# A change to a kernel

A Trainium2 kernel in Tile for eight cores. Each change is traced through the code before it is run; then its result is given, and at the end why.

## The inputs

From the reference program:

~~~python
D_MODEL = 2048
BATCH = 1
SEQ = 512
DEPTH = 1
CHUNK = 64
Q_BLOCK = 128
D_MIX = D_MODEL
FOX_WIDTH = D_MIX // 2
GLA_WIDTH = D_MIX - FOX_WIDTH
FOX_HEAD_DIM = 128
FOX_HEADS = FOX_WIDTH // FOX_HEAD_DIM
GLA_HEADS = 4
GLA_DV = GLA_WIDTH // GLA_HEADS
GLA_DK = GLA_DV // 2
GLA_KEY_WIDTH = GLA_HEADS * GLA_DK
GLA_GATE_RANK = 16
GLA_GATE_TEMP = 16.0
D_FF = 4 * D_MODEL
N_MOD = 6
EPS = 1e-6
IN_SIZES = (FOX_WIDTH, FOX_WIDTH, FOX_WIDTH, FOX_HEADS,
            GLA_KEY_WIDTH, GLA_KEY_WIDTH, GLA_WIDTH, GLA_GATE_RANK, GLA_WIDTH)
IN_OFFSETS = tuple(int(o) for o in np.cumsum(IN_SIZES)[:-1])
D_IN_PROJ = int(sum(IN_SIZES))
kernel_name = "hymba_fox_gla_sandwich_adaln_block"
_drawn_inputs = setup_float32
def setup_float32(seed: int = 0) -> dict:
    key = jax.random.key(0)
    ks = jax.random.split(key, 20)
    nrm = lambda k, shape, s: jax.random.normal(k, shape, jnp.float32) * s
    gain = lambda k, shape: 1.0 + nrm(k, shape, 0.02)
    L = DEPTH
    return {
        "x": nrm(ks[0], (BATCH, SEQ, D_MODEL), 1.0),
        "c": nrm(ks[1], (BATCH, D_MODEL), 1.0),
        "w_ada": nrm(ks[2], (L, D_MODEL, N_MOD * D_MODEL), 0.5 * D_MODEL ** -0.5),
        "b_ada": nrm(ks[3], (L, N_MOD * D_MODEL), 0.02),
        "g_pre_mix": gain(ks[4], (L, D_MODEL)),
        "g_post_mix": gain(ks[5], (L, D_MODEL)),
        "w_in": nrm(ks[6], (L, D_MODEL, D_IN_PROJ), D_MODEL ** -0.5),
        "b_fgate": 2.0 + nrm(ks[7], (L, FOX_HEADS), 0.1),
        "w_gla_a2": nrm(ks[8], (L, GLA_GATE_RANK, GLA_KEY_WIDTH), GLA_GATE_RANK ** -0.5),
        "b_gla_a2": nrm(ks[9], (L, GLA_KEY_WIDTH), 0.02),
        "g_fox_out": gain(ks[10], (L, FOX_HEADS, FOX_HEAD_DIM)),
        "g_gla_out": gain(ks[11], (L, GLA_HEADS, GLA_DV)),
        "w_out": nrm(ks[12], (L, D_MIX, D_MODEL), D_MIX ** -0.5),
        "g_pre_mlp": gain(ks[13], (L, D_MODEL)),
        "g_post_mlp": gain(ks[14], (L, D_MODEL)),
        "w_mlp_in": nrm(ks[15], (L, D_MODEL, D_FF), D_MODEL ** -0.5),
        "w_mlp_out": nrm(ks[16], (L, D_FF, D_MODEL), D_FF ** -0.5),
    }
def setup_float32(seed=0):
    import zlib
    import numpy as np
    out = dict(_drawn_inputs(seed))
    spreads = {}
    factors = {'g_pre_mix': 6.624,
     'g_post_mix': 21.421,
     'b_fgate': 6.149,
     'b_gla_a2': 8.0,
     'g_fox_out': 200.0,
     'g_gla_out': 70.855,
     'g_pre_mlp': 84.828,
     'g_post_mlp': 106.097}
    for name, (base, spread) in spreads.items():
        noise = np.random.default_rng([zlib.crc32(name.encode()), seed]).standard_normal(out[name].shape)
        drawn = base * np.exp(spread * noise) if base else spread * noise
        out[name] = __import__('jax').numpy.asarray(drawn.astype(out[name].dtype))
    for name, factor in factors.items():
        out[name] = (out[name] * factor).astype(out[name].dtype)
    return out
def setup_inputs():
    return {k: jnp.asarray(v).astype(jnp.bfloat16) for k, v in setup_float32(0).items()}
~~~

## The kernel

This version passes the check below. Parts that the changes do not touch are left out, as marked.

~~~python
import numpy as np
import ml_dtypes
import concourse.bass as bass
import concourse.tile as tile
from concourse import mybir
BF = mybir.dt.bfloat16
F16 = mybir.dt.float16
F32 = mybir.dt.float32
AF = mybir.ActivationFunctionType
ALU = mybir.AluOpType
GROUPS = [list(range(8))]
EPS = 1e-6
# ... lines 13 to 20 left out
def _consts():
# ... lines 22 to 27 left out
            bf[16 * r + t, 256 + t] = 1.0
            bf[16 * r + t, 288 + 16 + t] = 1.0
    f = np.zeros((128, 514), np.float32)
    f[:, 0:128] = (q[:, None] <= q[None, :])
    f[:, 128:256] = 1.0
# ... lines 33 to 44 stand in the diff
            pair[p, r] = float(p // 2 == r // 2)
    return bf.astype(ml_dtypes.bfloat16), f, o, pair
def kernel(tc: tile.TileContext, ins: dict, outs: list) -> None:
    nc = tc.nc
    out = outs[0]
# ... lines 50 to 54 left out
    pid = nc.partition_id()
# ... lines 56 to 58 left out
    from contextlib import ExitStack
    es = ExitStack()
    with es:
        pool = es.enter_context(tc.tile_pool(name="main", bufs=1))
        big = es.enter_context(tc.tile_pool(name="big", bufs=1))
        wk = es.enter_context(tc.tile_pool(name="wk", bufs=2))
        sm = es.enter_context(tc.tile_pool(name="sm", bufs=4))
        cm = es.enter_context(tc.tile_pool(name="cm", bufs=2))
        pfill = es.enter_context(tc.tile_pool(name="pfill", bufs=3, space=bass.MemoryType.PSUM))
        pat = es.enter_context(tc.tile_pool(name="pat", bufs=5, space=bass.MemoryType.PSUM))
        es.enter_context(tc.manual_schedule(engines={ET.SP, ET.PE}))
        def big_tile(kb, shape, name):
            return big.tile(shape, BF, name=name, offset=1024 * kb)
        def psum_fill(shape, dt=F32):
            return pfill.tile(shape, dt, name="ps_fill", tag="ps_fill")
        def psum_at(shape, dt=F32):
            return pat.tile(shape, dt, name="ps_at", tag="ps_at")
        chain = []
        streams = iter(range(1, 40))
        def ld(dst, src_, depth=4, after=None):
            ins_ = nc.sync.dma_start(out=dst, in_=src_).ins
            if after is not None:
                tc.add_manual_dep(ins_, after.name, SYNC, reason="leave the queues to the exchange")
            if len(chain) >= depth:
                tc.add_manual_dep(ins_, chain[-depth].name, SYNC, reason="bounded load queue")
            chain.append(ins_)
        def rearr(ap, pat_, **kw):
            return ap.rearrange(pat_, **kw)
        t_cb = pool.tile([128, 320], BF, name="t_cb")
        t_cf = pool.tile([128, 514], F32, name="t_cf")
        t_oh = pool.tile([36, 132], F16, name="t_oh")
        crow = pool.tile([128, 2], BF, name="crow")
        gpre_r = pool.tile([16, 128], BF, name="gpre_r")
        bada = ins["b_ada"][0].rearrange("(m j c) -> j m c", m=6, j=4)
        padaA = cm.tile([36, 2, 512], F16, name="padaA", tag="ag")
        g_id = pid // 2
        a2 = pool.tile([17, 128], BF, name="a2")
        gcol = pool.tile([128, 2], BF, name="gcol")
        fb = pool.tile([128, 1], BF, name="fb")
        pairm = pool.tile([8, 1], F32, name="pairm")
        x_res = pool.tile([128, 2, 512], BF, name="x_res")
        def ap_of(ap, dims, off=0):
            return bass.AP(ap.tensor, ap.offset + off, dims)
        sl = nc.scalar.dma_start
        with nc.allow_non_contiguous_dma(reason="parameter vectors"):
            nc.sync.dma_start(out=crow[:], in_=ins["c"][0:1, :].rearrange("o (k p) -> p (o k)", p=128))
            sl(out=t_oh[:], in_=d_co[:])
            sl(out=gpre_r[:], in_=ins["g_pre_mix"][0].rearrange("(k p) -> k p", p=128))
        nc.gpsimd.dma_start(out=padaA[32:36, :, :], in_=bada[:, 0:2, :])
# ... lines 108 to 119 stand in the diff
        load_ada(1)
        ld(x_t[0][:], xv[:, 0, :], depth=8)
        ld(x_t[1][:], xv[:, 1, :], depth=8)
        ident = t_cb[:, 0:128]
        ident16 = pool.tile([128, 128], F16, name="ident16")
        maskp = t_cb[:, 128:256]
        sel = [t_cb[:, 256:288], t_cb[:, 288:320]]
        triones = t_cf[:, 0:256]
        tri = t_cf[:, 0:128]
        onesf = t_cf[:, 128:256]
# ... lines 130 to 132 left out
        oh = t_oh[:, 0:4]
        eps_t = pool.tile([128, 1], F32, name="eps_t")
        nc.vector.memset(eps_t[:], EPS)
        ones16 = pool.tile([128, 128], F16, name="ones16")
        nc.vector.memset(ones16[:], 1.0)
        cf = pool.tile([128, 2], F32, name="cf")
        ce = pool.tile([128, 2], F32, name="ce")
        cact = pool.tile([128, 2, 32], BF, name="cact")
        nc.vector.memset(cact[:], 0.0)
        exp_c = nc.scalar.activation(ce[:], crow[:], AF.Exp, scale=-1.0)
        nc.vector.tensor_scalar(ce[:], ce[:], 1.0, None, ALU.add)
        nc.vector.reciprocal(cf[:], ce[:])
        with tc.issue_after(exp_c.ins), nc.allow_non_contiguous_dma(reason="parameter vectors"):
            sl(out=t_cb[:], in_=d_cb[:])
            sl(out=a2[0:16, :], in_=ins["w_gla_a2"][0][:, bass.ds(g_id * 128, 128)])
            sl(out=a2[16:17, :], in_=ins["b_gla_a2"][:, bass.ds(g_id * 128, 128)])
            sl(out=fb[:], in_=ins["b_fgate"][:, bass.ds(pid, 1)].to_broadcast([128, 1]))
            sl(out=gcol[:, 0:1], in_=ins["g_fox_out"][0, bass.ds(pid, 1), :].rearrange("o p -> p o"))
            sl(out=gcol[:, 1:2],
               in_=ins["g_gla_out"][0].rearrange("g (h p) -> (g h) p", h=2)[bass.ds(pid, 1), :].rearrange("o p -> p o"))
            sl(out=pairm[:], in_=d_pair[bass.ds(pid, 1), :].rearrange("o r -> r o"))
        nc.vector.tensor_tensor(cact[:, :, 0:1], crow[:].unsqueeze(2), cf[:].unsqueeze(2), ALU.mult)
        def ada_mod(m, dst):
            ps = psum_at([128, 512])
# ... lines 157 to 160 left out
            return nc.vector.tensor_copy(dst, ps[:]).ins
        def ada_gather(dst, src_):
            with tc.collective(replica_groups=GROUPS, shared_outs=[dst[0:32]], sems=1, stream=next(streams)) as cc:
                inc = cc.remote_dma_broadcast_einops(
                    dst[0:32], src_[0:128:32], remote_sem=cc.sems[0], repeat="R j m c -> S (R j) m c")
                cc.wait_inc(cc.sems[0], inc, acquire=[dst[0:32]])
# ... lines 167 to 170 left out
        w_in = ins["w_in"][0]
        wTG = big_tile(64, [128, 16, 272], "wTG")
        wTF = big_tile(0, [128, 16, 129], "wTF")
        wF = {n: big_tile(48 + 4 * i, [128, 16, 128], "w" + n) for i, n in enumerate(("gq", "fq", "fk", "gr"))}
        def load_cols(dst, off, width, **kw):
            ld(dst, w_in[:, bass.ds(off, width)].rearrange("(k p) c -> p k c", p=128), **kw)
        ld(t_cf[:], d_cf[:], depth=8)
        load_cols(wTG[:, :, 256:272], 5128, 16, depth=8)
        load_cols(wTG[:, :, 0:128], g_id * 128 + 3592, 128, after=last_mod)
        load_cols(wTG[:, :, 128:256], pid * 128 + 4104, 128)
        load_cols(wF["gq"][:], g_id * 128 + 3080, 128)
        with nc.allow_non_contiguous_dma(reason="forget gate column"):
            load_cols(wTF[:, :, 128:129], pid + 3072, 1)
# ... lines 184 to 198 stand in the diff
            nc.scalar.activation(tmp[:], ssq, AF.Ln, bias=eps_t[:], scale=1.0 / n)
            nc.scalar.activation(dst, tmp[:], AF.Exp, scale=-0.5)
        xn_of = {}
        def x_tile(c):
            ssq = sm.tile([128, 2], F32, name="ssq2")
            xn = wk.tile([128, 2048], F16, name="xn", tag="b4")
            junk = xn[:].bitcast(BF)
            nc.scalar.activation(junk[:, 0:1024], x_t[c][:, 0:1024], AF.Square, accum_out=ssq[:, 0:1])
            nc.vector.tensor_tensor_reduce(junk[:, 1024:2048], x_t[c][:, 1024:2048], x_t[c][:, 1024:2048], 1.0, 0.0,
                                           ALU.mult, ALU.add, ssq[:, 1:2])
            rs = sm.tile([128, 1], F32, name="rs")
            nc.vector.tensor_scalar(rs[:], ssq[:, 1:2], 1.0 / 2048, EPS, ALU.mult, ALU.add)
            nc.scalar.activation(rs[:], ssq[:, 0:1], AF.Ln, bias=rs[:], scale=1.0 / 2048)
            nc.scalar.activation(rs[:], rs[:], AF.Exp, scale=-0.5)
            nc.vector.tensor_scalar(xn[:], x_t[c][:], rs[:], None, ALU.mult)
            xn_of[c] = xn
        pg = psum_at([128, 16], BF)
# ... lines 216 to 221 left out
        x_tile(0)
        x_tile(1)
        done = {}
        active = []
        clock = [0.0]
        def start(name, gen, ready=0.0):
            active.append([name, gen, max(ready, 0.0), ()])
        def run(until=None):
            while active and (until is None or until not in done):
                t = clock[0]
                pick, soonest = None, None
                for u in active:
                    if any(n not in done for n in u[3]):
                        continue
                    r = max([u[2]] + [done[n] for n in u[3]])
                    if r <= t:
                        pick = u
                        break
                    if soonest is None or r < soonest:
                        soonest = r
                if pick is None:
                    assert soonest is not None, [u[0] for u in active]
                    clock[0] = soonest
                    continue
                pick[3] = ()
                try:
                    y = next(pick[1])
                    if y[0] == "at":
                        pick[2] = y[1]
                    elif y[0] == "need":
                        pick[2], pick[3] = 0.0, y[1]
                    else:
                        clock[0] += y[0]
                        pick[2] = clock[0] + y[1]
                except StopIteration:
                    done[pick[0]] = max(pick[2], clock[0])
                    active.remove(pick)
# ... lines 259 to 262 left out
        def scale_shift(pt, g, hf):
            for kk in range(4):
                k = 4 * g + kk
                g1, s1 = gs[:, k // 4, k % 4:k % 4 + 1], sh[:, k // 4, k % 4:k % 4 + 1]
                src_ = pt[:, kk].rearrange("p a b -> p (a b)")
                if k % 2 == 0:
                    nc.vector.tensor_scalar(xnT[hf][:, k, :], src_, g1, s1, ALU.mult, ALU.add)
                else:
                    nc.scalar.activation(xnT[hf][:, k, :], src_, AF.Identity, bias=s1, scale=g1)
        def mod_a():
            pts = [(psum_fill if g < 3 else psum_at)([128, 4, 2, 128], F16) for g in range(4)]
            for g in range(4):
                transposes(pts[g], g, 0, 0)
            pc = psum_at([128, 2, 4, 4])
# ... lines 277 to 279 left out
            nc.vector.scalar_tensor_tensor(gs[:], pc[:, 1].rearrange("p b j -> p j b"), 1.0, gpre_c[:], ALU.add, ALU.mult)
            nc.vector.tensor_copy(sh[:], pc[:, 0].rearrange("p b j -> p j b"))
            for g in range(4):
                transposes(pts[g], g, 0, 1)
            for g in range(4):
                scale_shift(pts[g], g, 0)
# ... lines 286 to 292 stand in the diff
                transposes(pt, g, 1, 1)
                scale_shift(pt, g, 1)
                yield (0.5, 0.2)
            yield (0.0, 0.8)
        fqT = pool.tile([128, 512], F32, name="fqT")
        fkT = pool.tile([128, 512], F32, name="fkT")
        gqT = pool.tile([128, 512], BF, name="gqT")
        fv = pool.tile([128, 4, 128], BF, name="fv")
        ffc = pool.tile([128, 4], F32, name="ffc")
        gkm = pool.tile([128, 2, 4, 128], BF, name="gkm")
        gv = pool.tile([128, 4, 128], BF, name="gv")
        ga_b = pool.tile([128, 4, 16], BF, name="ga_b")
        silT = pool.tile([128, 512], F32, name="silT")
# ... lines 306 to 312 stand in the diff
        def accumulate(ps, lhs, rhs, n):
            for k in range(16):
                nc.tensor.matmul(ps, lhs(k), rhs(k), start=(k == 0), stop=(k == 15))
                if k % 4 == 3 and k < 15:
                    yield (4 * n / 1950.0, 0.0)
        def tok(c, k):
            return xnT[c // 2][:, k, (c % 2) * 128:(c % 2) * 128 + 128]
        def proj_tg(c, at):
            yield ("need", ("mod%d" % (c // 2),))
            yield ("at", at)
            ps = psum_fill([128, 272])
            yield from accumulate(ps[:], lambda k: tok(c, k), lambda k: wTG[:, k, :], 272)
            nc.vector.tensor_copy(ga_b[:, c, :], ps[:, 256:272])
            for i in range(2):
                nc.scalar.mul(gkm[:, i, c, :], ps[:, 0:128], chunk_ind[:, i:i + 1])
            nc.vector.tensor_copy(gv[:, c, :], ps[:, 128:256])
            yield (0.56, 0.4)
        def proj_tf(c, at):
            yield ("need", ("mod%d" % (c // 2),))
            yield ("at", at)
            ps = psum_fill([128, 129])
            yield from accumulate(ps[:], lambda k: tok(c, k), lambda k: wTF[:, k, :], 129)
            nc.vector.tensor_copy(ffc[:, c:c + 1], ps[:, 128:129])
            nc.scalar.copy(fv[:, c, :], ps[:, 0:128])
            yield (0.27, 0.4)
        def proj_f(n, hf, at):
            yield ("need", ("mod%d" % hf,))
            yield ("at", at)
            ps = psum_fill([128, 256])
            yield from accumulate(ps[:], lambda k: wF[n][:, k, :], lambda k: xnT[hf][:, k, :], 256)
            tk = slice(256 * hf, 256 * hf + 256)
            if n == "gq":
                nc.scalar.mul(gqT[:, tk], ps[:], 128.0 ** -0.5)
            elif n == "fq":
                nc.scalar.mul(fqT[:, tk], ps[:], -(128.0 ** -0.5))
            elif n == "fk":
# ... lines 349 to 357 stand in the diff
            a = wk.tile(shape, F32, name=nm)
            nc.scalar.activation(a[:], z, AF.Abs)
            nc.scalar.activation(a[:], a[:], AF.Exp, scale=-1.0)
            nc.scalar.activation(a[:], a[:], AF.Ln, bias=1.0)
            nc.vector.scalar_tensor_tensor(dst, z, 0.0, a[:], ALU.min, ALU.subtract)
        gla_recv = pool.tile([8, 2, 256], F32, name="gla_recv")
        gla_row = pool.tile([1, 2, 256], F32, name="gla_row")
        def gla(hf):
            yield ("need", tuple("tg%d" % (2 * hf + i) for i in range(2)))
            pga = psum_at([16, 256], BF)
# ... lines 368 to 371 left out
            pz = psum_at([128, 256])
            for i in range(2):
                nc.tensor.matmul(pz[:, 128 * i:128 * i + 128], gaT[:, hf, 128 * i:128 * i + 128], a2[:], start=True, stop=True)
            la = wk.tile([128, 256], F32, name="la", bufs=1)
            log_sigmoid(la[:], pz[:], [128, 256], "lsg")
            yield (0.15, 2.1)
            pd = psum_at([128, 260])
# ... lines 379 to 381 left out
            dec = wk.tile([128, 260], F32, name="dec", bufs=1)
            nc.scalar.activation(dec[:], pd[:], AF.Exp, scale=1.0 / 16.0)
            kd = wk.tile([128, 2, 256], BF, name="kd", bufs=1)
            for i in range(2):
                nc.vector.tensor_tensor(kd[:, i, :], dec[:, 0:256],
                                        gkm[:, i, 2 * hf:2 * hf + 2, :].rearrange("p c k -> p (c k)"), ALU.mult)
            yield (0.6, 1.3)
            pu = psum_at([128, 4, 128])
# ... lines 390 to 392 left out
            for n in range(4):
                if hf == 0 and n == 0:
                    nc.vector.tensor_copy(stf[:, 0, :], pu[:, 0, :])
                else:
                    prev = stf[:, n - 1, :]  if n else stf[:, 3, :]
                    nc.vector.scalar_tensor_tensor(stf[:, n, :], prev, dec[:, 256 + n:257 + n], pu[:, n, :],
                                                   ALU.mult, ALU.add)
            st_b = wk.tile([128, 4, 128], BF, name="st_b", bufs=1)
            nc.scalar.copy(st_b[:], stf[:])
            yield (0.3, 2.2)
            yield ("need", ("gq%d" % hf,))
            po = psum_at([128, 256])
            for n in range(4):
                t0 = 256 * hf + 64 * n
# ... lines 407 to 413 stand in the diff
            nc.vector.tensor_copy(gla_row[:, hf, :], pr[:])
            with tc.collective(replica_groups=GROUPS, shared_outs=[gla_recv[:, hf, :]], sems=1, stream=next(streams)) as cc:
# ... lines 416 to 432 stand in the diff
            yield (0.0, 1.8)
            z = sm.tile([128, 2], F32, name="ffz")
            nc.vector.tensor_scalar(z[:], ffc[:, 2 * hf:2 * hf + 2], fb[:], None, ALU.add)
            log_sigmoid(lf[:, 2 * hf:2 * hf + 2], z[:], [128, 2], "lsf")
            lb = []
            for i in range(2):
                t = wk.tile([128, 128], F32, name=f"lfb{i}")
                nc.vector.tensor_scalar(t[:], onesf, lf[:, 2 * hf + i:2 * hf + i + 1], None, ALU.mult)
                lb.append(t)
            ps = psum_at([128, 256])
            nc.tensor.matmul(ps[:], lb[0][:], triones, start=True, stop=(False))
            nc.tensor.matmul(ps[:, 128:256], lb[1][:], tri, start=False, stop=(hf == 0))
            if hf == 0:
                nc.vector.tensor_tensor(lfb_sum[:], lb[0][:], lb[1][:], ALU.add)
            else:
                for i in range(2):
                    nc.tensor.matmul(ps[:, 128 * i:128 * i + 128], lfb_sum[:], onesf, start=False, stop=(i == 1))
            nc.vector.tensor_copy(cumb[:, 256 * hf:256 * hf + 256], ps[:])
            yield (0.8 + 0.5 * hf, 0.5)
        def fox(hf):
            yield ("need", ("cum%d" % hf, "fq%d" % hf, "fk%d" % hf))
            cs = (2 * hf, 2 * hf + 1)
            ps_, pTs = [], []
            for c in cs:
                n = 128 * (c + 1)
                ps = psum_at([128, 512])
                nc.tensor.matmul(ps[:, 0:n], fqT[:, 128 * c:128 * c + 128], fkT[:, 0:n], start=True, stop=False)
                nc.tensor.matmul(ps[:, n - 128:n], ident, maskp, start=False, stop=True)
                lg = wk.tile([128, 512], F32, name="lg", tag="f512", bufs=4)
                mn = sm.tile([128, 1], F32, name="mn")
                nc.vector.tensor_tensor_reduce(lg[:, 0:n], ps[:, 0:n], cumb[:, 0:n], 1.0, 3.0e38, ALU.add, ALU.min, mn[:])
                p = wk.tile([128, 512], F16, name="p")
                nc.scalar.activation(p[:, 0:n], lg[:, 0:n], AF.Exp, bias=mn[:], scale=-1.0)
# ... lines 466 to 468 left out
            for i, c in enumerate(cs):
                ppt = psum_at([128, 4, 128], F16)
                for kb in range(c + 1):
                    nc.tensor.transpose(ppt[:, kb, :], ps_[i][:, 128 * kb:128 * kb + 128], ident16[:])
                pT = wk.tile([128, 4, 128], F16, name="pT")
                nc.vector.tensor_copy(pT[:, 0:c + 1, :], ppt[:, 0:c + 1, :])
# ... lines 475 to 500 stand in the diff
        gg = pool.tile([128, 512], F32, name="gg")
        grow = big_tile(5, [128, 3, 512], "grow")
# ... lines 503 to 531 stand in the diff
                    nc.vector.scalar_tensor_tensor(dst[:], ps[:], 1.0, grow[:, 1, :], ALU.add, ALU.mult)
# ... lines 533 to 563 stand in the diff
            rs = sm.tile([128, 1], F32, name="rs")
            rstd_of(rs[:], pq[:], 2048)
            out_.append(rs)
        y_of = {}
# ... lines 568 to 579 stand in the diff
            yield ("need", ("mix%d" % hf, "ada"))
# ... lines 581 to 598 stand in the diff
            h2s = wk.tile([128, 512], BF, name="h2s")
            nc.scalar.copy(h2s[:], pt[:].rearrange("p a b -> p (a b)"))
            h2T = cm.tile([128, 8, 512], BF, name="h2T", tag="ag")
            with tc.collective(replica_groups=GROUPS, shared_outs=[h2T[:]], sems=1, stream=next(streams)) as cc:
                inc = cc.remote_dma_broadcast_einops(h2T[:], h2s[:], remote_sem=cc.sems[0], repeat="R p c -> S p R c")
                cc.wait_inc(cc.sems[0], inc, acquire=[h2T[:]])
            h2_of[hf] = h2T
            yield (0.3, 6.0)
        w1 = []
# ... lines 608 to 614 stand in the diff
                w1.append(t)
        def load_w2():
            w2v = ins["w_mlp_out"][0].rearrange("(k p) d -> p k d", p=128)
            for h in range(2):
                t = big_tile(32 + 16 * h, [128, 4, 2048], f"w2_{h}")
                for q in range(4):
                    ld(t[:, q, :], w2v[:, 4 * h + q, :], depth=2)
                w2.append(t)
        z_of = {}
# ... lines 624 to 636 stand in the diff
                ov = hid[:, f, :].rearrange("p (c R t) -> p R c t", R=8, c=2)
                r = wk.tile([128, 256], F32, name="relu")
                nc.scalar.activation(r[:], ps[:], AF.Relu)
                nc.vector.tensor_tensor(ov, r[:].rearrange("p (R c t) -> p R c t", R=8, c=2), rv, ALU.mult)
                yield (0.53, 0.0)
            yield (0.0, 0.9)
        def mlp_out(hf, at, hid):
            yield ("need", ("in%d" % hf,))
            yield ("at", at)
            for c in (0, 1):
                def mm(ps, j, c=c):
                    for f in range(8):
                        nc.tensor.matmul(ps[:], hid[:, f, 128 * c:128 * c + 128], w2[f // 4][:, f % 4, 512 * j:512 * j + 512],
# ... lines 650 to 703 stand in the diff
        start("tg2", proj_tg(2, 0.0))
        start("tg3", proj_tg(3, 0.0))
        start("gq1", proj_f("gq", 1, 0.0))
        start("tf2", proj_tf(2, 0.0))
        start("tf3", proj_tf(3, 0.0))
# ... lines 709 to 721 stand in the diff
        start("out1", mlp_out(1, 0.0, hids[1]))
        run()
~~~

## The check

Each version is built for the chip and then run in the instruction-level simulator with its race detector on. The run must end, and the outputs must be finite and agree with the reference within bounds. A version can fail by a data race, a semaphore race, a deadlock, NaN or inf, wrong values, a read of memory that it has not written, or a refusal by the build. The simulator fills memory that was never written with NaN and refuses most reads of bytes that still belong to an earlier tile. Tile gives a tile its slot at its first write; tiles of one tag take their slots in the order in which the code first writes them, while other ready work may be reordered; a deadlock over slots is found when the kernel is built. The race detector takes semaphore waits and drains, with what follows from them, as order. Queue order serves between TensorE's matmuls and transposes, except in the row-tile case below; on another engine it does not order a compute instruction's write after an earlier compute instruction's read, whatever the distance. It also counts as data races, when nothing orders them, two engines on one PSUM bank and 32-partition quadrant, reads included; two matmuls from different row tiles of one tiling mode into one bank and quadrant; and two Pool instructions in which different Q7 cores both read or both write the same 16 partitions, the cores being counted from each operand's start partition. A wait on an engine's compute instruction covers its earlier compute instructions. Most reads of SBUF or PSUM bytes last written under another tensor's name are refused, padding included.

## Change 1, to the kernel above

~~~diff
--- before.py
+++ after.py
@@ -33,12 +33,12 @@
     f[:, 256:384] = (q[:, None] // 64 == q[None, :] // 64) & (q[:, None] > q[None, :])
     f[:, 384] = (q < 64)
     f[:, 385] = (q >= 64)
-    f[:, 386:514] = (q[:, None] % 32 == q[None, :] % 32)
+    f[:, 386:514] = (q[:, None] % 16 == q[None, :] % 16) & (q[:, None] // 64 == q[None, :] // 64)
     o = np.zeros((36, 132), np.float32)
     for row in range(36):
         j = row % 4
         o[row, j] = 1.0
-        o[row, 4 + 32 * j:36 + 32 * j] = 1.0
+        o[row, 4:132] = (q // 16) % 4 == j
     pair = np.zeros((8, 8), np.float32)
     for p in range(8):
         for r in range(8):
@@ -108,12 +108,12 @@
         wada = ins["w_ada"][0].rearrange("(k p) n -> p k n", p=128)
         xv = ins["x"][0].rearrange("(c p) d -> p c d", p=128)
         ada_w = {}
-        ada_at = {0: 0, 1: 8, 2: 73, 3: 81, 4: 73, 5: 81}
+        ada_at = {0: 0, 1: 8, 2: 73, 3: 81, 4: 16, 5: 24}
         def load_ada(m):
             t = big_tile(ada_at[m], [128, 2, 2048], f"ada{m}")
             for q in range(2):
                 ld(t[:, :, q * 1024:(q + 1) * 1024], wada[:, :, m * 2048 + q * 1024:m * 2048 + (q + 1) * 1024],
-                   depth=8 if m < 2 else 3)
+                   depth=8 if m < 2 else 2)
             ada_w[m] = t
         x_t = [big_tile(16 + 4 * c, [128, 2048], f"x_t{c}") for c in range(4)]
         load_ada(0)
@@ -184,15 +184,12 @@
         load_cols(wTF[:, :, 0:128], pid * 128 + 2048, 128)
         load_cols(wF["fq"][:], pid * 128, 128)
         load_cols(wF["fk"][:], pid * 128 + 1024, 128)
-        ld(x_t[2][:], xv[:, 2, :])
-        ld(x_t[3][:], xv[:, 3, :])
-        load_cols(wF["gr"][:], pid * 128 + 5144, 128)
+        load_cols(wF["gr"][:], pid * 128 + 5144, 128, depth=3)
+        ld(x_t[2][:], xv[:, 2, :], depth=3)
+        ld(x_t[3][:], xv[:, 3, :], depth=3)
         wo = big_tile(8, [128, 2, 2048], "wo")
-        ld(wo[:, 0, :], ins["w_out"][0][bass.ds(pid * 128, 128), :])
-        ld(wo[:, 1, :], ins["w_out"][0][bass.ds(pid * 128 + 1024, 128), :])
-        pairB = pool.tile([8, 128], F32, name="pairB")
-        nc.vector.memset(pairB[:], 1.0)
-        nc.vector.tensor_scalar(pairB[:], pairB[:], pairm[:], None, ALU.mult)
+        ld(wo[:, 0, :], ins["w_out"][0][bass.ds(pid * 128, 128), :], depth=2)
+        ld(wo[:, 1, :], ins["w_out"][0][bass.ds(pid * 128 + 1024, 128), :], depth=2)
         xnT = [big_tile(32 + 8 * h, [128, 16, 256], f"xnT{h}") for h in range(2)]
         def rstd_of(dst, ssq, n):
             tmp = sm.tile([128, 1], F32, name="rs_tmp")
@@ -286,7 +283,10 @@
             clock[0] = 19.0
             yield (0.0, 0.0)
         def mod_b():
-            yield ("at", 41.0)
+            yield ("at", 41.5)
+            x_tile(2)
+            x_tile(3)
+            yield (0.0, 3.0)
             for g in range(4):
                 pt = psum_fill([128, 4, 2, 128], F16)
                 transposes(pt, g, 1, 0)
@@ -306,7 +306,8 @@
         lf = pool.tile([128, 4], F32, name="lf")
         cumb = pool.tile([128, 512], F32, name="cumb")
         catT = pool.tile([128, 2, 512], BF, name="catT")
-        o_gla = pool.tile([128, 2, 256], F32, name="o_gla")
+        rs_g = pool.tile([128, 4], F32, name="rs_g")
+        rs_f = pool.tile([128, 4], F32, name="rs_f")
         gaT = pool.tile([17, 2, 256], BF, name="gaT")
         nc.vector.memset(gaT[:], 1.0)
         stf = pool.tile([128, 4, 128], F32, name="stf")
@@ -349,9 +350,8 @@
                 nc.vector.tensor_copy(fkT[:, tk], ps[:])
             else:
                 e = wk.tile([128, 256], F32, name="sil_e")
-                nc.scalar.activation(e[:], ps[:], AF.Exp, scale=-1.0)
-                nc.vector.tensor_scalar(e[:], e[:], 1.0, None, ALU.add)
-                nc.vector.reciprocal(e[:], e[:])
+                log_sigmoid(e[:], ps[:], [128, 256], "lsg")
+                nc.scalar.activation(e[:], e[:], AF.Exp)
                 nc.vector.tensor_tensor(silT[:, tk], e[:], ps[:], ALU.mult)
             yield (0.53, 0.6)
         def log_sigmoid(dst, z, shape, nm):
@@ -407,7 +407,8 @@
                 nc.tensor.matmul(po[:, 64 * n:64 * n + 64], st_b[:, n, :], gqT[:, t0:t0 + 64], start=True, stop=True)
             sq = wk.tile([128, 256], F32, name="sq")
             nc.scalar.activation(sq[:], po[:], AF.Square)
-            nc.vector.tensor_copy(o_gla[:, hf, :], po[:])
+            og_ = wk.tile([128, 256], F32, name="rs256")
+            nc.vector.tensor_scalar(og_[:], po[:], gcol[:, 1:2], None, ALU.mult)
             yield (0.25, 0.6)
             pr = psum_at([1, 256])
             nc.tensor.matmul(pr[:], onesf[:, 0:1], sq[:], start=True, stop=True)
@@ -416,17 +417,20 @@
                 inc = cc.remote_dma_broadcast_einops(
                     gla_recv[:, hf, :], gla_row[:, hf, :], remote_sem=cc.sems[0], repeat="R o c -> S (R o) c")
                 cc.wait_inc(cc.sems[0], inc, acquire=[gla_recv[:, hf, :]])
-            yield (0.5, 6.0)
+            yield (0.5, 0.0)
             yield ("need", ("gr%d" % hf,))
-            tk = slice(256 * hf, 256 * hf + 256)
-            pq = psum_at([128, 256])
-            nc.tensor.matmul(pq[:], pairB[:], gla_recv[:, hf, :], start=True, stop=True)
-            rs = wk.tile([128, 256], F32, name="rs256")
-            nc.scalar.activation(rs[:], pq[:], AF.Ln, bias=eps_t[:], scale=1.0 / 256.0)
-            nc.scalar.activation(rs[:], rs[:], AF.Exp, scale=-0.5)
-            nc.vector.scalar_tensor_tensor(rs[:], o_gla[:, hf, :], gcol[:, 1:2], rs[:], ALU.mult, ALU.mult)
-            nc.vector.tensor_tensor(catT[:, 1, tk], rs[:], silT[:, tk], ALU.mult)
-            yield (0.6, 2.0)
+            nc.vector.tensor_tensor(catT[:, 1, 256 * hf:256 * hf + 256], og_[:], silT[:, 256 * hf:256 * hf + 256], ALU.mult)
+            yield (0.0, 0.6)
+        def gla_rs(hf):
+            yield ("need", ("gla%d" % hf,))
+            yield (0.0, 6.0)
+            pq = psum_at([128, 2])
+            for i in range(2):
+                nc.tensor.matmul(pq[:, i:i + 1], gla_recv[:, hf, 128 * i:128 * i + 128], pairm[:], start=True, stop=True)
+            tmp = sm.tile([128, 2], F32, name="rs2")
+            nc.scalar.activation(tmp[:], pq[:], AF.Ln, bias=eps_t[:], scale=1.0 / 256.0)
+            nc.scalar.activation(rs_g[:, 2 * hf:2 * hf + 2], tmp[:], AF.Exp, scale=-0.5)
+            yield (0.1, 0.5)
         lfb_sum = pool.tile([128, 128], F32, name="lfb_sum")
         def fox_cum(hf):
             yield ("need", tuple("tf%d" % (2 * hf + i) for i in range(2)))
@@ -475,26 +479,25 @@
                 pTs.append(pT)
                 yield (0.07 * (c + 1), 0.3 if i == 0 else 0.6)
             po = psum_at([128, 2, 128])
-            pl = psum_at([128, 2, 128])
             for i, c in enumerate(cs):
                 for kb in range(c + 1):
                     nc.tensor.matmul(po[:, i, :], fv[:, kb, :], pTs[i][:, kb, :], start=(kb == 0), stop=(kb == c))
+            pov = po[:].rearrange("p a b -> p (a b)")
+            nc.vector.tensor_scalar(catT[:, 0, 256 * hf:256 * hf + 256], pov, gcol[:, 0:1], None, ALU.mult)
+            sq = wk.tile([128, 256], F32, name="sq")
+            nc.scalar.activation(sq[:], pov, AF.Square)
+            yield (0.2 + 0.3 * hf, 0.5)
+            pss = psum_at([128, 4])
             for i, c in enumerate(cs):
+                nc.tensor.matmul(pss[:, i:i + 1], sq[:, 128 * i:128 * i + 128], onesf[:, 0:1], start=True, stop=True)
                 for kb in range(c + 1):
-                    nc.tensor.matmul(pl[:, i, :], ones16[:], pTs[i][:, kb, :], start=(kb == 0), stop=(kb == c))
-            sq = wk.tile([128, 256], F32, name="sq")
-            nc.scalar.activation(sq[:], po[:].rearrange("p a b -> p (a b)"), AF.Square)
-            rs = wk.tile([128, 256], F32, name="rs256")
-            nc.scalar.activation(rs[:], pl[:].rearrange("p a b -> p (a b)"), AF.Square, scale=(128.0 * EPS) ** 0.5)
-            yield (0.4 + 0.5 * hf, 0.6)
-            pss = psum_at([128, 256])
-            nc.tensor.matmul(pss[:], onesf, sq[:], start=True, stop=True)
-            nc.vector.tensor_tensor(rs[:], rs[:], pss[:], ALU.add)
-            nc.scalar.activation(rs[:], rs[:], AF.Ln, scale=1.0 / 128.0)
-            nc.scalar.activation(rs[:], rs[:], AF.Exp, scale=-0.5)
-            nc.vector.scalar_tensor_tensor(catT[:, 0, 256 * hf:256 * hf + 256], po[:].rearrange("p a b -> p (a b)"),
-                                           gcol[:, 0:1], rs[:], ALU.mult, ALU.mult)
-            yield (0.55, 2.2)
+                    nc.tensor.matmul(pss[:, 2 + i:3 + i], pTs[i][:, kb, :], ones16[:, 0:1], start=(kb == 0), stop=(kb == c))
+            l2 = sm.tile([128, 2], F32, name="rs2")
+            nc.scalar.activation(l2[:], pss[:, 2:4], AF.Square, scale=(128.0 * EPS) ** 0.5)
+            nc.vector.tensor_tensor(l2[:], l2[:], pss[:, 0:2], ALU.add)
+            nc.scalar.activation(l2[:], l2[:], AF.Ln, scale=1.0 / 128.0)
+            nc.scalar.activation(rs_f[:, 2 * hf:2 * hf + 2], l2[:], AF.Exp, scale=-0.5)
+            yield (0.3, 0.0)
         gm = pool.tile([128, 512], F32, name="gm")
         gf = pool.tile([128, 512], F32, name="gf")
         sf = pool.tile([128, 512], F32, name="sf")
@@ -503,29 +506,29 @@
         x1 = pool.tile([128, 2, 512], F32, name="x1")
         def load_rows():
             for i, nm in enumerate(("g_post_mix", "g_pre_mlp", "g_post_mlp")):
-                nc.sync.dma_start(out=grow[:, i, :],
-                                  in_=ins[nm][0].rearrange("(j c) -> j c", j=4).unsqueeze(1).to_broadcast([4, 32, 512]))
-            xr = ins["x"][0].rearrange("(h i r t) (j c) -> r h j i t c", h=2, i=2, r=8, j=4)
+                for ci in range(2):
+                    nc.sync.dma_start(out=grow[64 * ci:64 * ci + 64, i, :],
+                                      in_=ins[nm][0].rearrange("(j c) -> j c", j=4).unsqueeze(1).to_broadcast([4, 16, 512]))
+            xr = ins["x"][0].rearrange("(h i r t) (j c) -> r h i j t c", h=2, i=2, r=8, j=4)
             for hf in range(2):
-                for j in range(4):
-                    nc.sync.dma_start(out=x_res[32 * j:32 * j + 32, hf, :],
-                                      in_=xr[bass.ds(pid, 1), hf, j].rearrange("o i t c -> (o i) t c"))
+                for ci in range(2):
+                    nc.sync.dma_start(out=x_res[64 * ci:64 * ci + 64, hf, :],
+                                      in_=xr[bass.ds(pid, 1), hf, ci].rearrange("o j t c -> (o j) t c"))
         def rest_of_ada():
             ada_sR = cm.tile([128, 4, 512], F16, name="ada_sR", tag="ag")
             padaR = cm.tile([36, 4, 512], F16, name="padaR", tag="ag")
             nc.gpsimd.dma_start(out=padaR[32:36, :, :], in_=bada[:, 2:6, :])
             for m in range(2, 6):
+                load_ada(m)
+            for m in range(2, 6):
                 yield ("at", ADA_AT[m])
-                load_ada(m)
                 ada_mod(m, ada_sR[:, m - 2, :])
                 yield (0.6, 0.0)
             ada_gather(padaR, ada_sR)
             yield (0.0, 6.0)
             for m, dst in ((2, gm), (3, sf), (4, gf), (5, gg)):
                 ps = psum_at([128, 512])
-                for j in range(4):
-                    nc.tensor.matmul(ps[32 * j:32 * j + 32, :], t_oh[:, 4 + 32 * j:36 + 32 * j], padaR[:, m - 2, :],
-                                     start=True, stop=True)
+                nc.tensor.matmul(ps[:], t_oh[:, 4:132], padaR[:, m - 2, :], start=True, stop=True)
                 if m == 3:
                     nc.vector.tensor_copy(dst[:], ps[:])
                 elif m == 4:
@@ -533,31 +536,27 @@
                 else:
                     nc.vector.tensor_tensor(dst[:], ps[:], grow[:, 0 if m == 2 else 2, :], ALU.mult)
                 yield (0.35, 0.3)
-        def scatter_rows(c, mm, cost, res):
-            y = wk.tile([128, 2048], BF, name="y_part", tag="b4")
-            for j in range(4):
-                ps = psum_fill([128, 512])
-                yield from mm(ps, j)
-                if j % 2 == 0:
-                    nc.vector.tensor_copy(y[:, 512 * j:512 * j + 512], ps[:])
-                else:
-                    nc.scalar.copy(y[:, 512 * j:512 * j + 512], ps[:])
-                yield (cost, 0.0)
+        def scatter(c, y, res):
             yr = cm.tile([128, 2048], BF, name=f"y_recv{c % 2}", bufs=1)
             with tc.collective(replica_groups=GROUPS, shared_outs=[yr[:]], sems=1, stream=next(streams)) as cc:
                 inc = cc.remote_dma_broadcast_einops(yr[:], y[:], remote_sem=cc.sems[0], rearrange="R (S t) c -> S (R t) c")
                 cc.wait_inc(cc.sems[0], inc, acquire=[yr[:]])
             res[c] = yr
+        def sum_tile(ps, ci, yr):
+            for j in range(4):
+                p0 = 64 * ci + 32 * (j // 2)
+                nc.tensor.matmul(ps[p0:p0 + 32, :], sel[j % 2], yr[:, 512 * j:512 * j + 512], start=(j % 2 == 0), stop=(j % 2 == 1))
         def sum_rows(yrs):
             ps = psum_at([128, 512])
-            for i, yr in enumerate(yrs):
-                for j in range(4):
-                    nc.tensor.matmul(ps[32 * j:32 * j + 32, :], sel[i], yr[:, 512 * j:512 * j + 512], start=(i == 0), stop=(i == 1))
+            for ci in range(2):
+                sum_tile(ps, ci, yrs[ci])
             return ps
-        def row_rstd(src_, out_):
+        def row_rstd(src_, out_, rows=slice(0, 128)):
             sq = wk.tile([128, 512], F32, name="sq512", tag="f512", bufs=4)
             ssq = sm.tile([128, 1], F32, name="ssq")
-            nc.scalar.activation(sq[:], src_, AF.Square, accum_out=ssq[:])
+            if rows != slice(0, 128):
+                nc.vector.memset(ssq[:], 0.0)
+            nc.scalar.activation(sq[rows], src_, AF.Square, accum_out=ssq[rows])
             yield (0.0, 1.0)
             pq = psum_at([128, 1])
             nc.tensor.matmul(pq[:], m4, ssq[:], start=True, stop=True)
@@ -568,12 +567,19 @@
         def mix_out(hf):
             yield ("need", ("gla%d" % hf, "fox%d" % hf))
             for c in (2 * hf, 2 * hf + 1):
-                def mm(ps, j, c=c):
-                    for i in range(2):
-                        nc.tensor.matmul(ps[:], catT[:, i, 128 * c:128 * c + 128], wo[:, i, 512 * j:512 * j + 512],
-                                         start=(i == 0), stop=(i == 1))
-                    yield (0.0, 0.0)
-                yield from scatter_rows(c, mm, 0.55, y_of)
+                y = wk.tile([128, 2048], BF, name="y_part", tag="y")
+                tk = slice(128 * c, 128 * c + 128)
+                for j in range(4):
+                    cj = slice(512 * j, 512 * j + 512)
+                    ps0 = psum_fill([128, 512])
+                    nc.tensor.matmul(ps0[:], catT[:, 0, tk], wo[:, 0, cj], start=True, stop=True)
+                    ps1 = psum_at([128, 512])
+                    nc.tensor.matmul(ps1[:], catT[:, 1, tk], wo[:, 1, cj], start=True, stop=True)
+                    y0 = wk.tile([128, 512], F32, name="y0", tag="f512", bufs=4)
+                    nc.scalar.mul(y0[:], ps0[:], rs_f[:, c:c + 1])
+                    nc.vector.scalar_tensor_tensor(y[:, cj], ps1[:], rs_g[:, c:c + 1], y0[:], ALU.mult, ALU.add)
+                    yield (0.55, 0.15)
+                scatter(c, y, y_of)
             yield (0.0, 6.0)
         h2_of = {}
         def mid(hf):
@@ -581,18 +587,17 @@
             ps = sum_rows([y_of[2 * hf], y_of[2 * hf + 1]])
             yield (0.6, 0.0)
             r = []
+            yg = wk.tile([128, 512], F32, name="h2f", tag="f512", bufs=4)
+            nc.vector.tensor_tensor(yg[:], ps[:], gm[:], ALU.mult)
             yield from row_rstd(ps[:], r)
-            rs = r[0]
-            nc.vector.scalar_tensor_tensor(x1[:, hf, :], ps[:], rs[:], gm[:], ALU.mult, ALU.mult)
-            nc.vector.tensor_tensor(x1[:, hf, :], x1[:, hf, :], x_res[:, hf, :], ALU.add)
-            yield (0.1, 2.4)
-            yield from row_rstd(x1[:, hf, :], r)
-            rs2 = r[1]
+            nc.vector.scalar_tensor_tensor(x1[:, hf, :], yg[:], r[0][:], x_res[:, hf, :], ALU.mult, ALU.add)
+            yield (0.1, 1.8)
             h2f = wk.tile([128, 512], F32, name="h2f", tag="f512", bufs=4)
             h2 = wk.tile([128, 512], BF, name="h2")
-            nc.vector.scalar_tensor_tensor(h2f[:], x1[:, hf, :], rs2[:], gf[:], ALU.mult, ALU.mult)
-            nc.vector.tensor_tensor(h2[:], h2f[:], sf[:], ALU.add)
-            yield (0.1, 2.2)
+            yield from row_rstd(x1[:, hf, :], r)
+            nc.vector.tensor_tensor(h2f[:], x1[:, hf, :], gf[:], ALU.mult)
+            nc.vector.scalar_tensor_tensor(h2[:], h2f[:], r[1][:], sf[:], ALU.mult, ALU.add)
+            yield (0.1, 1.5)
             pt = psum_at([128, 4, 128], BF)
             for cc_ in range(4):
                 nc.tensor.transpose(pt[:, cc_, :], h2[:, 128 * cc_:128 * cc_ + 128], ident)
@@ -608,7 +613,7 @@
         w2 = []
         def load_w1():
             w1v = ins["w_mlp_in"][0].rearrange("(k p) f -> p k f", p=128)
-            for h, kb in ((0, 16), (1, 73)):
+            for h, kb in ((0, 73), (1, 16)):
                 t = big_tile(kb, [128, 8, 1024], f"w1_{h}")
                 for q in range(4):
                     ld(t[:, 2 * q:2 * q + 2, :], w1v[:, 8 * h + 2 * q:8 * h + 2 * q + 2, :], depth=2)
@@ -624,13 +629,13 @@
         def mlp_in(hf, at, hid):
             yield ("need", ("mid%d" % hf,))
             yield ("at", at)
-            h2T = h2_of[hf]
+            hv = h2_of[hf][:].rearrange("p r (b i j t) -> p r b i j t", b=4, i=2, j=4)
             for f in range(8):
                 ps = psum_fill([128, 256])
                 for k in range(16):
                     j, b = k // 4, k % 4
                     nc.tensor.matmul(ps[:], w1[k // 8][:, k % 8, 128 * f:128 * f + 128],
-                                     h2T[:, :, 128 * b + 32 * j:128 * b + 32 * j + 32], start=(k == 0), stop=(k == 15))
+                                     hv[:, :, b, :, j, :], start=(k == 0), stop=(k == 15))
                     if k % 4 == 3 and k < 15:
                         yield (0.53, 0.0)
                 rv = ps[:].rearrange("p (R c t) -> p R c t", R=8, c=2)
@@ -650,54 +655,64 @@
                                          start=(f == 0), stop=(f == 7))
                         if f in (1, 3, 5):
                             yield (0.53, 0.0)
-                yield from scatter_rows(2 * hf + c, mm, 0.53, z_of)
+                y = wk.tile([128, 2048], BF, name="y_part", tag="y")
+                for j in range(4):
+                    ps = psum_fill([128, 512])
+                    yield from mm(ps, j)
+                    if j % 2 == 0:
+                        nc.vector.tensor_copy(y[:, 512 * j:512 * j + 512], ps[:])
+                    else:
+                        nc.scalar.copy(y[:, 512 * j:512 * j + 512], ps[:])
+                    yield (0.53, 0.0)
+                scatter(2 * hf + c, y, z_of)
+                done["z%d" % (2 * hf + c)] = clock[0] + 5.5
             yield (0.0, 5.5)
-        def final(hf):
-            yield ("need", ("out%d" % hf,))
-            ps = sum_rows([z_of[2 * hf], z_of[2 * hf + 1]])
-            yield (0.6, 0.0)
+        def final(c):
+            hf, ci = c // 2, c % 2
+            yield ("need", ("z%d" % c,))
+            rows = slice(64 * ci, 64 * ci + 64)
+            ps = psum_at([128, 512])
+            sum_tile(ps, ci, z_of[c])
+            yg = wk.tile([128, 512], F32, name="h2f", tag="f512", bufs=4)
+            nc.vector.tensor_tensor(yg[rows], ps[rows], gg[rows], ALU.mult)
+            yield (0.5, 0.0)
             r = []
-            yield from row_rstd(ps[:], r)
-            rs = r[0]
-            o32 = wk.tile([128, 512], F32, name="h2f", tag="f512", bufs=4)
+            yield from row_rstd(ps[rows], r, rows)
             ob = wk.tile([128, 512], BF, name="h2")
-            nc.vector.scalar_tensor_tensor(o32[:], ps[:], rs[:], gg[:], ALU.mult, ALU.mult)
-            nc.vector.tensor_tensor(ob[:], o32[:], x1[:, hf, :], ALU.add)
+            nc.vector.scalar_tensor_tensor(ob[rows], yg[rows], r[0][rows], x1[rows, hf, :], ALU.mult, ALU.add)
             og = cm.tile([128, 8, 512], BF, name="og", tag="ag")
-            with tc.collective(replica_groups=GROUPS, shared_outs=[og[:]], sems=1, stream=next(streams)) as cc:
-                inc = cc.remote_dma_broadcast_einops(og[:], ob[:], remote_sem=cc.sems[0], repeat="R p c -> S p R c")
-                cc.wait_inc(cc.sems[0], inc, acquire=[og[:]])
+            with tc.collective(replica_groups=GROUPS, shared_outs=[og[rows]], sems=1, stream=next(streams)) as cc:
+                inc = cc.remote_dma_broadcast_einops(og[rows], ob[rows], remote_sem=cc.sems[0], repeat="R p c -> S p R c")
+                cc.wait_inc(cc.sems[0], inc, acquire=[og[rows]])
             ov = out[0].rearrange("(c r t) d -> c t r d", c=4, r=8)
             for j in range(4):
-                for ci in range(2):
-                    eng = nc.sync if ci == 0 else nc.scalar
-                    eng.dma_start(out=ov[2 * hf + ci, :, :, 512 * j:512 * j + 512],
-                                  in_=og[32 * j + 16 * ci:32 * j + 16 * ci + 16, :, :])
+                eng = nc.sync if j % 2 == 0 else nc.scalar
+                p0 = 64 * ci + 16 * j
+                eng.dma_start(out=ov[c, :, :, 512 * j:512 * j + 512], in_=og[p0:p0 + 16, :, :])
             yield (0.1, 0.0)
-        ADA_AT = {2: 48.0, 3: 51.5, 4: 55.0, 5: 58.5}
+        ADA_AT = {2: 48.5, 3: 51.5, 4: 55.0, 5: 58.5}
         start("mod0", mod_a())
         run()
         done["mod0"] = 20.0
         start("mix0", mix_out(0))
+        start("grs0", gla_rs(0))
         start("fox0", fox(0))
         start("gla0", gla(0))
         start("cum0", fox_cum(0))
-        start("tg0", proj_tg(0, 22.0))
-        start("tg1", proj_tg(1, 22.0))
-        start("gq0", proj_f("gq", 0, 25.0))
+        start("tg0", proj_tg(0, 21.5))
+        start("tg1", proj_tg(1, 21.5))
+        start("gq0", proj_f("gq", 0, 24.5))
         start("tf0", proj_tf(0, 28.8))
         start("tf1", proj_tf(1, 28.8))
         start("fq0", proj_f("fq", 0, 31.7))
         start("fk0", proj_f("fk", 0, 34.6))
+        start("gr0", proj_f("gr", 0, 37.5))
         run("fk0")
-        load_rows()
-        x_tile(2)
-        x_tile(3)
-        start("mod1", mod_b())
-        start("gr0", proj_f("gr", 0, 40.6))
         start("ada", rest_of_ada())
         start("mid0", mid(0))
+        start("mod1", mod_b())
         start("mix1", mix_out(1))
+        start("grs1", gla_rs(1))
         start("fox1", fox(1))
         start("gla1", gla(1))
         start("cum1", fox_cum(1))
@@ -709,13 +724,15 @@
         start("fq1", proj_f("fq", 1, 0.0))
         start("fk1", proj_f("fk", 1, 0.0))
         start("gr1", proj_f("gr", 1, 0.0))
+        run("tg2")
+        load_rows()
         run("gr1")
         load_w1()
         load_w2()
-        hids = [wk.tile([128, 8, 256], BF, name=f"hid{h}", tag="b4h") for h in range(2)]
+        hids = [wk.tile([128, 8, 256], BF, name=f"hid{h}", tag="b4") for h in range(2)]
         start("mid1", mid(1))
-        start("final0", final(0))
-        start("final1", final(1))
+        for c in range(4):
+            start("final%d" % c, final(c))
         start("in0", mlp_in(0, 72.0, hids[0]))
         start("out0", mlp_out(0, 0.0, hids[0]))
         start("in1", mlp_in(1, 0.0, hids[1]))
~~~

### Trace

1. The hunks, in order.
- `_consts`: columns 386:514 of `f` become same `q % 16` and same `q // 64`; `o[row, 4:132]` selects `(q // 16) % 4 == j`.
- `ada_at`: ada4 and ada5 move to KiB 16 and 24, with depth 2.
- Loads: `gr` is issued before `x_t[2]`, `x_t[3]`; `pairB` goes.
- `mod_b`: takes over `x_tile(2)` and `x_tile(3)`.
- Pool tiles: `o_gla` goes; `rs_g`, `rs_f` [128,4] F32 arrive.
- `gr`: sigmoid through `log_sigmoid`.
- `gla`: stores `og_` times `silT`, with no rstd. The new `gla_rs` writes `rs_g`.
- `fox`: stores unscaled `po`, with `pss` [128,4], and writes `rs_f`.
- `load_rows`, `rest_of_ada`, `sum_tile`, `row_rstd`: new (ci, j, t) row layout.
- `mix_out`: two PSUM tiles, scaled by `rs_f` and `rs_g`.
- `mid`, `final`: reordered; four finals, each on 64 rows.
- `y_part` gets tag "y"; `hids` join "b4"; starts are re-timed.

2. Row layout. `sum_tile` uses p0 = 64·ci + 32·(j//2). For ci=1, j=3, p0 is 96 and `sel[1]` fills the quadrant's upper 16 rows, so rows 112..127 = 64·1+16·3+t. The new mask sums equal q%16 inside one half of 64, which is the four j of one token. `t_oh` picks (q//16)%4 = j. The loads `64 * ci:64 * ci + 64` with (j t) agree, as does `hv` with (b i j t). The layout is consistent.

3. Flags in `sum_tile`: j=0 starts and j=1 stops in one quadrant, then j=2 and j=3 use the next. The Trainium skill's PSUM page says that a first matmul clears bits for its bank and quadrants only. Each group ends before another opens in its quadrant, so the sums hold. In `pss`, column 0 completes, then column 2, then 1, then 3; a later start clears bits, not data. That closes too.

4. Is part of `ssq` unwritten in a final? For half rows, `nc.vector.memset(ssq[:], 0.0)` precedes the accumulating Square on `ssq[rows]`, so `m4` contracts 128 defined rows. `ps[rows]`, `yg[rows]`, `ob[rows]` and `og[rows]` are each written before they are read, on starts 0 or 64.

5. Does ada5 overwrite `x_t[2]` and `x_t[3]`? Each of those is 4 KiB, at KiB 24 and 28; ada5 covers 24..32. `ada` stands before `mod1` in the active list with ready 0.0, so its loads are written in code before `x_tile(2)`, which waits for 41.5. A tile's release depends on all its accessors, so the ada5 load has to wait for `x_tile(2)` and `x_tile(3)`. Those need the earlier `x_t` loads on the SP queue and `xn` slots freed by the half 0 transposes, none of which comes after ada5. No cycle is shown; this remains delicate.

6. Tags. "b4" first serves xn0..xn3, then hid0 and hid1, each 4096 bytes, in two slots; the xn are finished by `mod1`. "f512" has 4 slots, and each holder (`lg`, `y0`, `yg`, `h2f`, `sq512`) ends shortly after, with at most one further tile needed meanwhile. "ag" passes from h2T to og after `mlp_in`; no PE instruction after a final waits for its og. Streams: 2+2+8+2+4 = 18 of 39. Space falls by `o_gla` and `pairB`; "y" replaces "b4h" at equal size.

7. Arithmetic. The skipped rstd is per token, so applying it to rows of `ps0` and `ps1` after the projection is equivalent. `pss` columns 0:2 hold sums of squares and 2:4 hold l; (128·EPS·l² + sum)/128 equals the former formula. `pq[:, i:i+1]` contracts 8 ranks with `pairm`, one column per token block. The operands match: F32 with F32, F16 with F16.

8. New names: who writes `rs_f` and `rs_g` before `mix_out` reads them? The read is `nc.vector.scalar_tensor_tensor(y[:, cj], ps1[:], rs_g[:, c:c + 1], y0[:], ALU.mult, ALU.add)`. `rs_f` comes from `fox`, which `mix_out` names in `("gla%d" % hf, "fox%d" % hf)`. `rs_g` is written only in `gla_rs`, task "grs0", which is not in that need. Neither tile has a memset, and no line left out of the earlier version can name `rs_g`. So only the emission order decides.

9. The order by the clock, for hf=0. `gr0` begins at 37.5, taking four pieces of about 0.53 each, so it ends near 39.6 plus 0.6, later by whatever `fox0` inserts. `gla0` then emits `catT[:, 1, ...]`, yields `(0.0, 0.6)` and is done near 40.8. `gla_rs` then meets its need and yields `(0.0, 6.0)`: `pick[2] = clock[0] + y[1]`, near 46.8. Only after that are its matmuls and its write of `rs_g` emitted.

10. When is `mix0` ready? `fk0` is done near 39.0. `fox0` then runs stages whose yields are left out, transposes 0.07+0.3 and 0.14+0.6, then 0.2+0.5, then `yield (0.3, 0.0)`: about 41.1 plus the unseen stages. To pass 46.8 those stages would need nearly six microseconds, against at most 0.74 for each printed `fox(0)` stage. `fox0` also stands early in the list, ahead of `gr0`. So `mix0` is ready near 41 to 43.

11. Can `grs0` slip in first? At that moment its ready time lies about 6 after `gla0`, and the scan takes the first unit with `r <= t`; `mix0` is first in the list and would win even a tie. So `mix_out(0)` emits the read of `rs_g[:, 0:1]` with no write of `rs_g` traced before it. Dependencies follow traced accesses, so the later write becomes a write after a read, and no wait makes the read follow it. Half 1 has the same shape, with `mix1` started before `grs1`.

12. Weighing. The layout, flags, tags and arithmetic close; the ada5 reuse is held by releases. The `rs_g` read precedes its only writer in emission order, and no schedule of engines repairs that. The forecast is that `mix_out(0)` is refused for reading never-written bytes of `rs_g`, with the NaN fill behind it as the alternative label.

Verdict before the run: it reads memory that it has not written, or goes out of bounds (chance of passing: 6 in 100).

### Result

The version read memory that it had not written, or went out of bounds.

~~~text
concourse.bass_interp.WorkerFailure: Worker process crashed during simulation: 1 (exit code 1), 2 (exit code 1), 3 (exit code 1), 4 (exit code 1), 5 (exit code 1), 6 (exit code 1), 7 (exit code 1), 8 (exit code 1)
Worker 1 raised RuntimeError: Attempt to read data for sbuf tensor rs_g_258 (id: 60) accessed memory that's uninitialized
(The other workers' errors are in this exception's `raised`, and on stderr.)
~~~

## Trying a fix

Steps 8 to 11 found this: every worker fails reading `rs_g`, which `mix_out` uses while its only writer, `gla_rs`, is absent from the need line. A repair must emit both halves' writes first; naming "grs0" and "grs1" in that need does so whatever the clock says.

~~~diff
--- before.py
+++ after.py
@@ -566,5 +566,5 @@
         y_of = {}
         def mix_out(hf):
-            yield ("need", ("gla%d" % hf, "fox%d" % hf))
+            yield ("need", ("grs%d" % hf, "fox%d" % hf))
             for c in (2 * hf, 2 * hf + 1):
                 y = wk.tile([128, 2048], BF, name="y_part", tag="y")
~~~

`gla_rs` itself needs `gla`, so the new need still covers `catT[:, 1]`, and the write of `rs_g` is now traced before its read. No cycle arises, since `gla_rs` needs nothing from `mix_out`. `mix0` moves to about 49 and interleaves with `ada`; `load_rows` still precedes the reads of `grow` near 65. Slots and space totals stay the same. The remaining risk is a fault in the untried second half, such as the reuse by ada5 or the four finals. Chance of passing: 80 in 100.

The patched version passed the check.

The run confirms that the new need cures the fault: the write of `rs_g` is traced before its read in both halves. It was not run on a chip. The need puts the whole of `mix_out` behind `gla_rs`, its matmuls on the manually scheduled `ET.PE` included, although only the scaling of `y` reads `rs_g`. The cause says "every worker fails reading `rs_g`"; only "Worker 1 raised RuntimeError" is printed with that name, and the other seven are shown with exit code 1 alone.

## Why change 1 failed

Tile takes dependencies from the accesses traced so far, so the order in which `run` emits the tasks decides whether a read waits for its write or the write for the read. Before the change the rstd was applied inside `gla`, which the need of `mix_out` names, so no reader could be emitted ahead of it.

A chip would be harmed too (not run): the code orders nothing that puts a scale into `rs_g` before `y` is multiplied by it, so stale SBUF bytes would be used.

The trace in hindsight. The forecast was right. Steps 8 to 11 decided it. Step 10 leaned on left-out yields of `fox` and bounded them by comparison; the result fits that bound, though the message does not say which read failed.

Step 6's count of streams stands: 2 `ada_gather`, the first of them presumably called in left-out lines, 2 `gla`, 8 `scatter`, 2 `mid` and 4 `final` make 18. Step 1 is inexact where it says that `fox` stores unscaled `po`: the code still multiplies `po` by `gcol[:, 0:1]`, and only the rstd is left off.

The "ada5" order of step 5 is settled by the patched version passing with it.

To carry over. When a change moves a buffer's only write into a new generator task, check that every reader's "need" names that task, or one that itself needs it, because the emission order decides which dependency Tile sees.
